# A change to a kernel

A Trainium2 kernel in Tile. Each change is traced through the code before it is run; then its result is given, and at the end why.

## The inputs

From the reference program:

~~~python
D_MODEL = 2048
BATCH = 1
SEQ = 256
DEPTH = 1
MEM_LEN = 256
ROPE_THETA = 500000.0
EPS = 1e-6
Q_BLOCK = 128
NEG = -1e30
NSA_HEADS = 16
NSA_KV_HEADS = 4
NSA_HPG = NSA_HEADS // NSA_KV_HEADS
NSA_DK = 96
NSA_DV = 64
NSA_ROT = NSA_DK // 4
CMP_BLOCK = 32
CMP_STRIDE = 16
SEL_BLOCK = 64
SEL_TOPK = 16
WINDOW = 512
MLA_HEADS = 16
MLA_NOPE = 64
MLA_ROPE = 32
MLA_DV = 64
MLA_Q_RANK = 512
MLA_KV_RANK = 256
XA_HEADS = 4
XA_DIM = 128
D_FF = 4 * D_MODEL
SPLITS = (NSA_HEADS * NSA_DK,
          NSA_KV_HEADS * NSA_DK, NSA_KV_HEADS * NSA_DV,
          NSA_KV_HEADS * NSA_DK, NSA_KV_HEADS * NSA_DV,
          NSA_KV_HEADS * NSA_DK, NSA_KV_HEADS * NSA_DV,
          NSA_HEADS * 3,
          MLA_Q_RANK, MLA_KV_RANK, MLA_ROPE,
          D_MODEL, D_MODEL)
D_IN = (NSA_HEADS * NSA_DK + 3 * NSA_KV_HEADS * (NSA_DK + NSA_DV) + NSA_HEADS * 3
        + MLA_Q_RANK + MLA_KV_RANK + MLA_ROPE + 2 * D_MODEL)
PLE_DIM = 256
HEAD_DIM = 128
ATTN_HEADS = 8
def setup_inputs(seed=0):
    out = dict(first_inputs(seed))
    for name, value in second_inputs(seed + 1).items():
        if name != "x":
            out[name + "_2"] = value
    return out
def setup_inputs(seed=0):
    import zlib
    import numpy as np
    out = dict(_drawn_inputs(seed))
    spreads = {}
    factors = {'g_mix': 7.244,
     'cmp_pos_k': 8.0,
     'cmp_pos_v': 8.0,
     'mla_g_q': 8.0,
     'mla_g_kv': 8.0,
     'g_xattn': 8.0,
     'g_mem': 8.0,
     'g_mlp': 2.667,
     'q_norm_2': 8.0,
     'k_norm_2': 8.0,
     'g_ret_2': 3.051,
     'g_ple_2': 22.522,
     'b_ple_gate_2': 200.0}
    for name, (base, spread) in spreads.items():
        noise = np.random.default_rng([zlib.crc32(name.encode()), seed]).standard_normal(out[name].shape)
        drawn = base * np.exp(spread * noise) if base else spread * noise
        out[name] = __import__('jax').numpy.asarray(drawn.astype(out[name].dtype))
    for name, factor in factors.items():
        out[name] = (out[name] * factor).astype(out[name].dtype)
    return out
~~~

## The kernel

This version passes the check below. Parts that the changes do not touch are left out, as marked.

~~~python
from contextlib import ExitStack
import numpy as np
import concourse.bass as bass
import concourse.tile as tile
from concourse import mybir
from concourse._compat import with_exitstack
F32 = mybir.dt.float32
F32R = mybir.dt.float32r
BF16 = mybir.dt.bfloat16
AF = mybir.ActivationFunctionType
ALU = mybir.AluOpType
AX = mybir.AxisListType
PSUM = bass.MemoryType.PSUM
T = 256
D = 2048
EPS = 1e-6
NEG = -1e30
NSA_ORDER = dict(q=0, kc=1536, vc=1920, ks=2176, vs=2560, kw=2816, vw=3200, g=3456)
C_MLA = 3504
# ... lines 20 to 23 left out
def _tables():
# ... lines 25 to 27 left out
    def rope(inv):
        ang = np.arange(T, dtype=f)[:, None] * inv.astype(f)[None, :]
        return [tok(np.cos(ang).astype(f)), tok(np.sin(ang).astype(f))]
# ... lines 31 to 58 left out
        self.w, self.row0, self.nkt, self.c, self.n = w, row0, nkt, c, n
        self.raw = None
class Plan:
    def __init__(self):
        self.ev = []
        self.pend = []
    def f(self, fn):
        self.ev.append(("f", fn))
# ... lines 67 to 75 left out
    def defer(self, n, fn):
        self.pend.append((n, fn))
    def flush(self):
        for _, g in self.pend:
            self.f(g)
        self.pend = []
    def merge(self, steps, filler, lead=0.0, frac=1.0):
        total = sum(e[0] == "p" for e in filler)
        done = at = 0
        n = len(steps)
        for i in range(n + 1):
            goal = total if i == n else min(total, (lead + i / n) * total * frac)
            while at < len(filler) and (done < goal or filler[at][0] == "f"):
                if filler[at][0] == "p":
                    done += 1
                self.ev.append(filler[at])
                at += 1
            if i < n:
                self.ev.append(("f", steps[i]))
        self.ev.extend(filler[at:])
def cut(c0, c1):
    n = c1 - c0
    full = n // 512
    rest = n - full * 512
    out = [(c0 + 512 * i, 512) for i in range(full)]
    if rest and rest < 256:
        full -= 1
        out = out[:full]
        a = (512 + rest) // 4 * 2
        out += [(c0 + 512 * full, a), (c0 + 512 * full + a, 512 + rest - a)]
    elif rest:
        out.append((c0 + 512 * full, rest))
    return out
@with_exitstack
def block_kernel(ctx: ExitStack, tc: tile.TileContext, ins, out):
    nc = tc.nc
    PE, ACT, DVE, POOL = nc.tensor, nc.scalar, nc.vector, nc.gpsimd
    R_BUFS, H_BUFS = 3, 4
    def w2(name):
        return ins[name][0]
    const = ctx.enter_context(tc.tile_pool(name="const", bufs=1))
# ... lines 117 to 120 left out
    rawp = ctx.enter_context(tc.tile_pool(name="rawp", bufs=R_BUFS))
    hlp = ctx.enter_context(tc.tile_pool(name="hlp", bufs=H_BUFS))
# ... lines 123 to 125 left out
    def slot(tag, shape, dt=F32):
        return big.tile(shape, dt, tag=tag, name=tag)
    def xpair(s):
        return (slot(f"x{s}h", [128, 16, 256], F32R), slot(f"x{s}l", [128, 16, 256], F32R))
    def t2(shape=(128, 512), dt=F32):
        return t2p.tile(list(shape), dt, tag="t2", name="t2")
    def t4(shape, dt=F32):
        return t4p.tile(list(shape), dt, tag="t4", name="t4")
    def sm(n):
        return smp.tile([128, 8], F32, tag="sm", name="sm")[:, :n]
    def mbank():
        return mp.tile([128, 512], F32, tag="m", name="m")
    tab = const.tile([128, TABLES.shape[1]], F32, name="tab")
    gcol = const.tile([128, N_GAIN], F32, name="gcol")
# ... lines 140 to 153 stand in the diff
        return tab[:, a:a + n]
    ident = tb("ident")
    def gain(name):
        i = GAINS.index(name)
        a = sum(GAIN_K[:i])
        return lambda kt: gcol[:, a + kt:a + kt + 1]
    def rsqrt(dst, ss, dim):
        ACT.activation(out=dst, in_=ss, func=AF.Sqrt, scale=1.0 / dim, bias=eps)
        DVE.reciprocal(out=dst, in_=dst)
    def split(hi, lo, src, g=None):
# ... lines 164 to 166 left out
        else:
            ACT.activation(out=hi, in_=src, func=AF.Copy, scale=g)
            DVE.scalar_tensor_tensor(
                out=lo, in0=src, scalar=g, in1=hi.bitcast(F32), op0=ALU.mult, op1=ALU.subtract)
    def fetch(ch):
        ch.raw = rawp.tile([128, 4, 512], F32, tag="raw", name="raw")
        nc.sync.dma_start(
# ... lines 174 to 184 stand in the diff
        chunks = []
        for e in pieces:
            if not chunks or chunks[-1] is not e[1]:
                chunks.append(e[1])
        assert len(set(map(id, chunks))) == len(chunks)
        st = dict(dma=0, conv=0, freed=0)
        ready = {}
        def dma_to(n):
            while st["dma"] < min(n, len(chunks)):
                fetch(chunks[st["dma"]])
                st["dma"] += 1
        def conv_to(n):
            while st["conv"] < min(n, len(pieces)):
                _, ch, k0, nk, _ = pieces[st["conv"]]
                ready[st["conv"]] = convert(ch, k0, nk)
                st["conv"] += 1
                if k0 + nk == ch.nkt:
                    st["freed"] += 1
                    dma_to(st["freed"] + R_BUFS)
        i = 0
        for e in events:
# ... lines 206 to 212 stand in the diff
                i += 1
    def linear(plan, w, kt_n, c0, c1, x, evac, row0=0, xk0=0, nb=None):
        blocks = nb or cut(c0, c1)
        for b, (c, n) in enumerate(blocks):
            acc = []
# ... lines 218 to 232 stand in the diff
                                PE.matmul(o, lhsT=xh[:, xk0 + kt, ts], rhs=lo[:, j, :n], start=False, stop=False)
                                PE.matmul(o, lhsT=xl[:, xk0 + kt, ts], rhs=hi[:, j, :n], start=False,
                                          stop=(kt == kt_n - 1))
                    plan.piece(ch, k0, nk, fn)
            plan.f(lambda b=b, c=c, n=n, acc=acc: evac(b, c - c0, n, [a[:, :n] for a in acc]))
    def to_T(src, x, kt0, nkt, g=None):
        for j0 in range(0, nkt, 2):
# ... lines 240 to 247 left out
            else:
                for j in range(m):
                    kt = kt0 + j0 + j
                    split(x[0][:, kt, :], x[1][:, kt, :], ps[:, j * 256:j * 256 + 256], g(kt))
    def square_sum(src, acc, junk):
        ACT.activation(out=junk, in_=src, func=AF.Square, accum_out=acc)
    def rope(eng, x1, x2, c1, s1, c2, s2, shape):
# ... lines 255 to 266 left out
        eng.tensor_tensor(out=x2, in0=x2, in1=b, op=ALU.add)
    def bc(ap, shape):
        return ap.to_broadcast(list(shape))
    def attend(units, scale):
        stt = {}
        def scores(u):
            U = units[u]
# ... lines 274 to 283 stand in the diff
            p = t2()
            for i in range(n):
                ACT.activation(out=p[:, i * nk:(i + 1) * nk], in_=ps[:, i * nk:(i + 1) * nk], func=AF.Exp,
                               scale=scale, bias=mx[:, i:i + 1], accum_out=sums[:, i:i + 1])
            stt[u] = (p, sums, nk, n)
        def turn(u):
            p, sums, nk, n = stt[u]
# ... lines 291 to 303 left out
        def values(u):
            U = units[u]
            pt, rs, nk, n = stt.pop(u)
# ... lines 307 to 309 left out
            for i in range(n):
                nb = nk // 128
# ... lines 312 to 315 left out
        steps = []
        for i in range(len(units) + 2):
# ... lines 318 to 323 left out
            if i < len(units):
                steps.append(("scores", i, lambda u=i: scores(u)))
        return steps
    main = Plan()
    S = {}
    x_d, mem_d = ins["x"], ins["mem"]
    rstd0, rq, rkv, rh1, rmem, rmlp = (keep(2) for _ in range(6))
# ... lines 331 to 367 stand in the diff
            self.key = key
        def __getitem__(self, i):
            return S[self.key][i]
    XA, XB = Pair("A"), Pair("B")
    def scaled_copy(dst, src, r):
        ACT.activation(out=dst, in_=src, func=AF.Copy, scale=r)
    def evac_m(b, c, n, ps):
        if b == 0:
            S["zm"] = [t4([128, 1024]) for _ in range(2)]
        for t in range(2):
            scaled_copy(S["zm"][t][:, c:c + n], ps[t], rstd0[:, t:t + 1])
    w_in = w2("w_in")
    linear(pl, w_in, 16, C_MLA, C_GA, XA, evac_m)
    cnt = 0
    for e in pl.ev:
# ... lines 383 to 405 stand in the diff
            rope(POOL, k[:, None, 0:16], k[:, None, 16:32], c[:, None, :], s[:, None, :], c[:, None, :],
                 s[:, None, :], (1, 16))
    def krope_T():
        ps = mbank()
        for t in range(2):
            PE.transpose(ps[0:32, t * 128:t * 128 + 128], S["zm"][t][:, 768:800], ident)
        S["krT"] = slot("bd", [128, 4, 4, 64])[0:32].rearrange("p a b c -> p (a b c)")[:, 0:256]
        DVE.tensor_copy(S["krT"], ps[0:32, 0:256])
    zn = {}
    def evac_z(b, c, n, ps):
        if b == 0:
            for t in range(2):
                zn[t] = slot(("xBh", "xBl")[t], [128, 3504])
# ... lines 419 to 432 stand in the diff
        for t in range(2):
            scaled_copy(S["qm"][:, t, c:c + n], ps[t], rq[:, t:t + 1])
        if b == 2:
            for t in range(2):
                q = S["qm"][:, t, :].rearrange("p (h d) -> p h d", d=96)
                cc = bc(tb("cos_b")[:, None, 16 * t:16 * t + 16], [128, 16, 16])
                sc = bc(tb("sin_b")[:, None, 16 * t:16 * t + 16], [128, 16, 16])
                rope(POOL, q[:, :, 64:80], q[:, :, 80:96], cc, sc, cc, sc, (16, 16))
    def evac_ukv(which):
        def fn(b, c, n, ps):
            if b == 0 and which == 0:
                S["kv"] = slot("Gb", [128, 2, 2, 1024])
            for t in range(2):
                scaled_copy(S["kv"][:, which, t, c:c + n], ps[t], rkv[:, t:t + 1])
# ... lines 447 to 451 left out
    sc96 = 96 ** -0.5
    qT, kT = {}, {}
    def heads_T(dst, src, width, heads):
        for i0 in range(0, heads, 2):
# ... lines 456 to 469 left out
        ps = mbank()
# ... lines 471 to 479 left out
    def tri_units(g, q_of, k_of, v_of, dv, evac_of):
        us = []
        for t, hs in ((0, (0, 1, 2, 3)), (1, (0, 1)), (1, (2, 3))):
            nk = 128 * (t + 1)
            us.append(dict(
                ent=lambda t=t, hs=hs, nk=nk: [
# ... lines 486 to 489 left out
    def mla_evac(g, t, hs):
        def fn(po, rs):
            if "ob" not in S:
                S["ob"] = slot("h1", [128, 2, 1024])
            n = len(hs)
            h = 4 * g + hs[0]
            o = S["ob"][:, t, h * 64:(h + n) * 64].rearrange("p (a b) -> p a b", a=n)
            DVE.tensor_tensor(out=o, in0=po, in1=bc(rs.unsqueeze(2), [128, n, 64]), op=ALU.mult)
        return fn
    units = []
    for g in range(4):
        us = tri_units(
            g, lambda g, i: qT[g][0:96, i, :], lambda g, i: kT[g][0:96, i, :],
# ... lines 503 to 526 stand in the diff
    cmp_sb = const.tile([128, 4, 16], F32, name="kccT")
    def cmp_load():
        a = slot("Gb", [128, 4096])
        S["w1k"] = a[0:96, 0:3072].rearrange("p (i j) -> p i j", j=96)
        S["w2k"] = a[0:96, 3072:3168]
        S["w2v"] = a[0:64, 3168:3232]
        ACT.dma_start(out=S["w1k"], in_=w2("cmp_w1_k").rearrange("(i d) j -> d i j", d=96))
# ... lines 534 to 537 left out
    def cmp_kT():
        S["kcT"] = t4([128, 4, 256])[0:96]
        heads_T(S["kcT"], lambda t, i: zn[t][:, N["kc"] + 96 * i:N["kc"] + 96 * i + 96], 96, 4)
    def cmp_vT():
        S["vcT"] = t4([128, 4, 256])[0:64]
        ps = mbank()
# ... lines 544 to 548 left out
        ACT.activation(out=vv[:, :, 0, :], in_=ps[0:64, :].rearrange("p (a b) -> p a b", a=2), func=AF.Copy)
        DVE.tensor_copy(vv[:, :, 1, :], ps[64:128, :].rearrange("p (a b) -> p a b", a=2))
    def cmp_mm(d, src, pos, wkey, quarter):
        if quarter == 0:
            S["cps"] = mbank()
        i0 = 8 * quarter
# ... lines 555 to 561 stand in the diff
    def gelu2(d, dst):
        x, y = t2([128, 512])[0:d, 0:60], t2([128, 512])[0:d, 0:60]
        DVE.tensor_copy(x, S["cps"][0:d, 0:60])
        DVE.tensor_tensor(out=y, in0=x, in1=x, op=ALU.mult)
        DVE.tensor_scalar(out=y, in0=y, scalar1=0.044715, scalar2=1.0, op0=ALU.mult, op1=ALU.add)
        DVE.tensor_tensor(out=y, in0=y, in1=x, op=ALU.mult)
        ACT.activation(out=y, in_=y, func=AF.Tanh, scale=float(np.sqrt(2.0 / np.pi)))
        DVE.scalar_tensor_tensor(out=dst, in0=y, scalar=1.0, in1=x, op0=ALU.add, op1=ALU.mult)
# ... lines 570 to 574 left out
        ps = mbank()
        PE.matmul(ps[0:96, 0:60], lhsT=S["w2k"], rhs=S["g2k"], start=True, stop=True)
        DVE.memset(cmp_sb, 0.0)
        DVE.tensor_scalar(out=cmp_sb[0:96, :, 0:15], in0=ps[0:96, 0:60].rearrange("p (a b) -> p a b", a=4),
                          scalar1=0.5, scalar2=None, op0=ALU.mult)
# ... lines 580 to 588 left out
        ps = mbank()
# ... lines 590 to 608 left out
        ps = mbank()
# ... lines 610 to 621 left out
        DVE.tensor_reduce(out=mx, in_=s8, axis=AX.X, op=ALU.max)
        POOL.tensor_tensor(out=s8, in0=s8, in1=bc(mx.unsqueeze(2), [128, 8, 16]), op=ALU.subtract)
# ... lines 624 to 627 left out
        DVE.tensor_reduce(out=sums, in_=pc[:, :, :, 0:16].rearrange("p t h c -> p (t h) c"), axis=AX.X, op=ALU.add)
        DVE.tensor_scalar(out=sums, in0=sums, scalar1=1e-30, scalar2=None, op0=ALU.max)
        DVE.reciprocal(out=sums, in_=sums)
        DVE.tensor_tensor(out=sums.rearrange("p (t h) -> p t h", t=2), in0=sums.rearrange("p (t h) -> p t h", t=2),
                          in1=gv[:, :, 4 * g:4 * g + 4, 0], op=ALU.mult)
        S["cs", g] = sums
    def cmp_turn(g):
        ps = mbank()
# ... lines 636 to 642 left out
        ps = mbank()
# ... lines 644 to 652 left out
    def nsa_evac(kind):
        def of(g, t, hs):
            def fn(po, rs):
                n = len(hs)
                h = 4 * g + hs[0]
                DVE.tensor_tensor(out=rs, in0=rs, in1=gv[:, t, h:h + n, 1 + kind], op=ALU.mult)
                o = S["oa"][:, t, h * 64:(h + n) * 64].rearrange("p (a b) -> p a b", a=n)
                tmp = t2()[:, :n * 64].rearrange("p (a b) -> p a b", a=n)
                DVE.tensor_tensor(out=tmp, in0=po, in1=bc(rs.unsqueeze(2), [128, n, 64]), op=ALU.mult)
                POOL.tensor_tensor(out=o, in0=o, in1=tmp, op=ALU.add)
            return fn
        return of
    gates = Plan()
    def evac_gate(which):
        tag = ("Ga", "Gb")[which]
        def fn(b, c, n, ps):
            if b == 0:
                S[tag] = slot(tag, [128, 2, 2048])
            for t in range(2):
                scaled_copy(S[tag][:, t, c:c + n], ps[t], rstd0[:, t:t + 1])
# ... lines 673 to 681 stand in the diff
    steps += [cmp_v2, cmp_v3]
    units = []
    for g in range(4):
        for kind, vo in ((0, N["vs"]), (1, N["vw"])):
            units += tri_units(
# ... lines 687 to 691 left out
    for kind, u, fn in attend(units, sc96):
        g = u // 6
        if u % 6 == 0 and kind == "scores":
            inserted.append(lambda g=g: cmp_scores(g))
        inserted.append(fn)
        if u % 6 == 0 and kind == "turn":
            inserted.append(lambda g=g: cmp_turn(g))
# ... lines 699 to 717 stand in the diff
    def evac_o(which, n):
        tag = ("Ga", "Gb")[which]
        def fn(b, c, w, ps):
            for t in range(2):
                a = t2()
                DVE.tensor_tensor(out=a, in0=ps[t], in1=S[tag][:, t, 512 * n:512 * n + 512], op=ALU.mult)
                if which == 1:
                    mix[n, t] = a
                else:
                    POOL.tensor_tensor(out=mix[n, t], in0=mix[n, t], in1=a, op=ALU.add)
        return fn
    def mixed_T(n):
        if n == 0:
            S["A2"] = xpair("A")
        to_T(lambda t, j: mix[n, t][:, 128 * j:128 * j + 128], S["A2"], 4 * n, 4)
    for n in range(4):
# ... lines 734 to 740 stand in the diff
        for t in range(2):
            h[t] = slot(f"h{t}", [128, 2048])
            nc.sync.dma_start(out=h[t], in_=x_d[128 * t:128 * t + 128, :])
    def acc_h(c, n, ps, scale=None):
        for t in range(2):
            o = h[t][:, c:c + n]
            if scale is None:
                DVE.tensor_tensor(out=o, in0=ps[t], in1=o, op=ALU.add)
            else:
                DVE.scalar_tensor_tensor(out=o, in0=ps[t], scalar=scale[:, t:t + 1], in1=o, op0=ALU.mult, op1=ALU.add)
    def h_stat(n, ss):
        for t in range(2):
            square_sum(h[t][:, 512 * n:512 * n + 512], ss[:, 4 * t + n:4 * t + n + 1], t2())
    def h_rstd(dst, ss):
        a = sm(2)
        DVE.tensor_reduce(out=a, in_=ss.rearrange("p (t n) -> p t n", t=2), axis=AX.X, op=ALU.add)
        rsqrt(dst, a, D)
    def h_T(n, key, sl, g):
# ... lines 759 to 781 stand in the diff
        S["mem"] = slot("Gb", [128, 2, 2048])
        nc.sync.dma_start(out=S["mem"], in_=mem_d.rearrange("(t p) d -> p t d", p=128))
    def mem_stat():
        ss = sm(8)
        for t in range(2):
# ... lines 787 to 793 left out
        for kt in range(2 * i, 2 * i + 2):
# ... lines 795 to 807 left out
    def evac_x(key, r):
        def fn(b, c, n, ps):
            if key == "qx":
                S["xg"] = slot("Gb", [128, 4, 2, 512])
            i = ("qx", "kx", "vx").index(key)
            S[key] = [S["xg"][:, i, t, :] for t in range(2)]
            for t in range(2):
                scaled_copy(S[key][t], ps[t], r[:, t:t + 1])
# ... lines 816 to 819 left out
    main.pend = []
# ... lines 821 to 828 left out
        S[dst] = t4([128, 4, 256])
# ... lines 830 to 832 left out
    ev = kv.ev
# ... lines 834 to 838 left out
    def x_evac(t, hs):
        def fn(po, rs):
            S["ox", t] = S["xg"][:, 3, t, :]
            n = len(hs)
            o = S["ox", t][:, hs[0] * 128:(hs[0] + n) * 128].rearrange("p (a b) -> p a b", a=n)
            DVE.tensor_tensor(out=o, in0=po, in1=bc(rs.unsqueeze(2), [128, n, 128]), op=ALU.mult)
        return fn
    units = []
    for t, hs in ((0, (0, 1)), (1, (0, 1)), (0, (2, 3)), (1, (2, 3))):
        units.append(dict(
            ent=lambda t=t, hs=hs: [(S["qxT"][:, i, t * 128:t * 128 + 128], S["kxT"][:, i, :], 256, False) for i in hs],
# ... lines 850 to 852 left out
    ev = kv.ev
# ... lines 854 to 856 left out
    main.merge([s[2] for s in xs if s[0] != "values"], ev[2:])
    for s in xs:
        if s[0] == "values":
            main.f(s[2])
    def x_oT():
        a = slot("Ga", [128, 2, 4, 256], F32R)
# ... lines 863 to 875 stand in the diff
        def fn(b, c, n, ps):
            for t in range(2):
                r, q = t2(), t2()
                ACT.activation(out=r, in_=ps[t], func=AF.Relu)
                DVE.scalar_tensor_tensor(out=q, in0=ps[t], scalar=0.0, in1=r, op0=ALU.max, op1=ALU.mult)
                hid[t] = q
                hid[j, t] = q
        return fn
    def hid_T(j, sl):
        if j % 4 == 0:
            S["HID"] = xpair(sl)
        src = [hid[j, 0], hid[j, 1]]
        to_T(lambda t, i: src[t][:, 128 * i:128 * i + 128], S["HID"], 4 * (j % 4), 4)
    gfb = {}
    def load_gf():
        gfb[0] = slot("Ga", [128, 2048])
        nc.sync.dma_start(out=gfb[0], in_=ins["g_final"].partition_broadcast(128))
    ssf = keep(8)
# ... lines 894 to 913 stand in the diff
            main.defer(2, lambda j=j: hid_T(j, "A"))
            if j == 12:
                main.f(load_gf)
# ... lines 917 to 927 stand in the diff
            POOL.tensor_scalar(out=h[t], in0=h[t], scalar1=r_a[:, t:t + 1], scalar2=None, op0=ALU.mult)
    def qk_tables():
        for i, nm in enumerate(("q_norm_2", "k_norm_2")):
            g = t2([128, 512])[:, 0:128]
            nc.sync.dma_start(out=g, in_=ins[nm].partition_broadcast(128))
# ... lines 933 to 941 left out
    def evac_z2(b, c, n, ps):
# ... lines 943 to 945 left out
        for t in range(2):
            scaled_copy(z2[t][:, c:c + n], ps[t], r_b[:, t:t + 1])
    def evac_zr(b, c, n, ps):
        if b == 0:
            zr[0] = slot("Ga", [128, 2, 2048])
            zr[1] = slot("Gb", [128, 2, 2048])
# ... lines 952 to 965 stand in the diff
    z2p = Plan()
    linear(z2p, w_in2, 16, 0, 3072, XH3, evac_z2)
    z2p.pend = main.pend
# ... lines 969 to 975 stand in the diff
            n_p += 1
# ... lines 977 to 989 stand in the diff
        k = t4([128, 4, 256])
        heads_T(k, lambda t, i: z2[t][:, 1024 + (4 * g + i) * 128:1024 + (4 * g + i) * 128 + 128], 128, 4)
        qT[g], kT[g] = q, k
    def moba_evac(g, t, hs):
        def fn(po, rs):
            n = len(hs)
            hh = 4 * g + hs[0]
            o = z2[t][:, hh * 128:(hh + n) * 128].rearrange("p (a b) -> p a b", a=n)
            DVE.tensor_tensor(out=o, in0=po, in1=bc(rs.unsqueeze(2), [128, n, 128]), op=ALU.mult)
        return fn
    units = []
# ... lines 1001 to 1023 left out
        ps = mbank()
# ... lines 1025 to 1029 left out
        DVE.scalar_tensor_tensor(out=a[:, 0:256], in0=ps[:, 0:256], scalar=sx, in1=dec[:, 0:256],
                                 op0=ALU.mult, op1=ALU.mult)
        DVE.scalar_tensor_tensor(out=a[:, 256:384], in0=ps[:, 256:384], scalar=sx, in1=dec[:, 0:128],
                                 op0=ALU.mult, op1=ALU.mult)
# ... lines 1034 to 1061 left out
    def b2_oT(which, half):
        if "O2" not in S:
            S["O2"] = xpair("B")
        src = (lambda t: z2[t]) if which == 0 else (lambda t: zr[0][:, t, :])
        g = None
        if which:
            gr = gain("g_ret_2")
            g = lambda kt: gr(kt - 8)
        to_T(lambda t, j: src(t)[:, 512 * half + 128 * j:512 * half + 128 * j + 128], S["O2"], 8 * which + 4 * half, 4, g)
# ... lines 1071 to 1078 left out
    ret_steps = [lambda: ret_prep(0), lambda: ret_scores(0)]
    for hh in range(8):
        if hh == 3:
            ret_steps.append(lambda: ret_prep(1))
        if hh < 7:
            ret_steps.append(lambda hh=hh: ret_scores(hh + 1))
# ... lines 1085 to 1099 stand in the diff
        def fn(b, c, n, ps):
            for t in range(2):
                sg[t] = sg[j, t] = t2()
                ACT.activation(out=sg[j, t], in_=ps[t], func=AF.Silu, scale=rffn[:, t:t + 1])
        return fn
    def evac_up(j):
        def fn(b, c, n, ps):
            for t in range(2):
                q = sg[j, t]
                DVE.scalar_tensor_tensor(out=q, in0=ps[t], scalar=rffn[:, t:t + 1], in1=q, op0=ALU.mult, op1=ALU.mult)
                hid[j, t] = q
# ... lines 1111 to 1121 left out
    for hb, nj in enumerate((4, 4, 3)):
        for j in range(4 * hb, 4 * hb + nj):
            linear(main, w2("w_gate_2"), 16, 0, 0, XH4, evac_gate2(j), nb=[(512 * j, 512)])
            linear(main, w2("w_up_2"), 16, 0, 0, XH4, evac_up(j), nb=[(512 * j, 512)])
            main.defer(2, lambda j=j: hid_T(j, "B"))
        if hb < 2:
            linear(main, w2("w_down_2"), 16, 0, 2048, XHID, lambda b, c, n, ps: acc_h(c, n, ps), row0=2048 * hb)
# ... lines 1129 to 1151 stand in the diff
    "w_in", "cmp_w1_k", "cmp_w2_k", "cmp_w1_v", "cmp_w2_v", "mla_w_uq", "mla_w_uk", "mla_w_uv", "w_o_nsa", "w_o_mla",
    "w_out", "xa_wq", "xa_wkv", "xa_wo", "w_ff1", "w_ff2", "w_in_2", "w_o_2", "w_gate_2", "w_up_2", "w_down_2",
    "w_ple_gate_2", "w_ple_proj_2",
]
def host_layout(inputs):
# ... lines 1157 to 1182 left out
~~~

## The check

Each version is built for the chip and then run in the instruction-level simulator with its race detector on. The run must end, and the outputs must be finite and agree with the reference within bounds. A version can fail by a data race, a semaphore race, a deadlock, NaN or inf, wrong values, a read of memory that it has not written, or a refusal by the build. The simulator fills memory that was never written with NaN and refuses most reads of bytes that still belong to an earlier tile. Tile gives a tile its slot at its first write; tiles of one tag take their slots in the order in which the code first writes them, while other ready work may be reordered; a deadlock over slots is found when the kernel is built.

## Change 1, to the kernel above

~~~diff
--- before.py
+++ after.py
@@ -140,14 +140,14 @@
     posk = const.tile([96, 32], F32, name="posk")
     posv = const.tile([64, 32], F32, name="posv")
     identb = const.tile([128, 128], BF16, name="identb")
-    maskb = const.tile([128, 128], BF16, name="maskb")
+    maskb = const.tile([128, 2, 512], BF16, name="maskb")
     eps = const.tile([128, 1], F32, name="eps")
-    stat = const.tile([128, 160], F32, name="stat")
+    stat = const.tile([128, 192], F32, name="stat")
     stat_at = [0]
     def keep(n):
         a = stat_at[0]
         stat_at[0] += n
-        assert stat_at[0] <= 160
+        assert stat_at[0] <= 192
         return stat[:, a:a + n]
     def tb(name):
         a, n = TAB_AT[name]
@@ -174,11 +174,11 @@
             out=ch.raw[:, :ch.nkt, :ch.n],
             in_=ch.w[ch.row0:ch.row0 + 128 * ch.nkt, ch.c:ch.c + ch.n].rearrange("(k p) n -> p k n", p=128))
     def convert(ch, k0, nk):
-        hi = hlp.tile([128, 2, 512], F32R, tag="hi", name="hi")
-        lo = hlp.tile([128, 2, 512], F32R, tag="lo", name="lo")
+        hi, lo = (hlp.tile([128, 1024], F32R, tag=a, name=a)[:, :nk * ch.n].rearrange("p (k n) -> p k n", n=ch.n)
+                  for a in ("hi", "lo"))
         src = ch.raw[:, k0:k0 + nk, :ch.n]
-        ACT.activation(out=hi[:, :nk, :ch.n], in_=src, func=AF.Copy)
-        DVE.tensor_tensor(out=lo[:, :nk, :ch.n], in0=src, in1=hi[:, :nk, :ch.n].bitcast(F32), op=ALU.subtract)
+        ACT.activation(out=hi, in_=src, func=AF.Copy)
+        DVE.tensor_tensor(out=lo, in0=src, in1=hi.bitcast(F32), op=ALU.subtract)
         return hi, lo
     def run(events):
         pieces = [e for e in events if e[0] == "p"]
@@ -206,7 +206,7 @@
             if e[0] == "f":
                 e[1]()
             elif e[0] == "start":
-                dma_to(R_BUFS)
+                dma_to(e[1])
             else:
                 conv_to(i + 3)
                 e[4](*ready.pop(i))
@@ -218,15 +218,16 @@
             for k in range(0, kt_n, 4):
                 m = min(4, kt_n - k)
                 ch = Chunk(w, row0 + 128 * k, m, c, n)
-                for k0 in range(0, m, 2):
-                    nk = min(2, m - k0)
+                step = 4 if n <= 256 else 2
+                for k0 in range(0, m, step):
+                    nk = min(step, m - k0)
                     def fn(hi, lo, k=k, k0=k0, nk=nk, n=n, acc=acc):
                         if not acc:
                             acc.extend(accp.tile([128, 512], F32, tag="acc", name="acc") for _ in range(2))
                         xh, xl = x[0], x[1]
-                        for j in range(nk):
-                            kt = k + k0 + j
-                            for t in range(2):
+                        for t in range(2):
+                            for j in range(nk):
+                                kt = k + k0 + j
                                 o = acc[t][:, :n]
                                 ts = slice(t * 128, t * 128 + 128)
                                 PE.matmul(o, lhsT=xh[:, xk0 + kt, ts], rhs=hi[:, j, :n], start=(kt == 0), stop=False)
@@ -274,10 +275,12 @@
             ent = U["ent"]()
             nk, n = ent[0][2], len(ent)
             ps = mbank()
-            for i, (lhsT, rhs, _, causal) in enumerate(ent):
-                PE.matmul(ps[:, i * nk:(i + 1) * nk], lhsT=lhsT, rhs=rhs, start=True, stop=not causal)
-                if causal:
-                    PE.matmul(ps[:, (i + 1) * nk - 128:(i + 1) * nk], lhsT=identb, rhs=maskb, start=False, stop=True)
+            causal = ent[0][3]
+            if causal:
+                PE.matmul(ps, lhsT=identb, rhs=maskb[:, nk // 128 - 1, :], start=True, stop=False)
+            for i, (lhsT, rhs, _, _) in enumerate(ent):
+                PE.matmul(ps[:, i * nk:(i + 1) * nk], lhsT=lhsT, rhs=rhs, start=not causal,
+                          stop=not causal or i == n - 1)
             mx, sums = sm(n), sm(n)
             DVE.tensor_reduce(out=mx, in_=ps[:, :n * nk].rearrange("p (a b) -> p a b", a=n), axis=AX.X, op=ALU.max)
             DVE.tensor_scalar(out=mx, in0=mx, scalar1=-scale, scalar2=None, op0=ALU.mult)
@@ -331,37 +334,51 @@
     r2mlp = keep(2)
     ss8 = keep(8)
     gsig = keep(96)
+    def load_xt(k0, nk):
+        nc.sync.dma_start(
+            out=S["xT"][:, k0:k0 + nk, :],
+            in_=ins["x_t"][128 * k0:128 * (k0 + nk), :].rearrange("(k p) t -> p k t", p=128))
     def start():
         ACT.dma_start(out=gcol, in_=ins["gain_cols"])
         S["xT"] = slot("Ga", [128, 16, 256])
-        for i in range(4):
-            ACT.dma_start(
-                out=S["xT"][:, 4 * i:4 * i + 4, :],
-                in_=ins["x_t"][512 * i:512 * i + 512, :].rearrange("(k p) t -> p k t", p=128))
+        S["A"] = xpair("A")
+        S["x0"] = slot("Gb", [128, 2, 2048])
+        DVE.memset(eps, EPS)
+        load_xt(0, 2)
+    def start2():
+        load_xt(2, 2)
+    def start3():
+        load_xt(4, 4)
+        load_xt(8, 8)
+    def start4():
+        nc.sync.dma_start(out=S["x0"], in_=x_d.rearrange("(t p) d -> p t d", p=128))
         ACT.dma_start(out=tab, in_=ins["tables"])
         ACT.dma_start(out=posk, in_=ins["pos_k_t"])
         ACT.dma_start(out=posv, in_=ins["pos_v_t"])
-        DVE.memset(eps, EPS)
-        S["x0"] = slot("Gb", [128, 2, 2048])
-    def start2():
-        nc.sync.dma_start(out=S["x0"], in_=x_d.rearrange("(t p) d -> p t d", p=128))
-        S["A"] = xpair("A")
     def x_split(i):
         g = gain("g_mix")
-        for kt in range(4 * i, 4 * i + 4):
+        for kt in range(2 * i, 2 * i + 2):
             split(S["A"][0][:, kt, :], S["A"][1][:, kt, :], S["xT"][:, kt, :], g(kt))
     def x_stat():
         DVE.tensor_copy(identb, ident)
-        DVE.tensor_copy(maskb, tb("mask"))
+        DVE.memset(maskb, 0.0)
+        for i in range(4):
+            DVE.tensor_copy(maskb[:, 0, 128 * i:128 * i + 128], tb("mask"))
+        for i in (1, 3):
+            DVE.tensor_copy(maskb[:, 1, 128 * i:128 * i + 128], tb("mask"))
         ss = sm(2)
         junk = slot("h0", [128, 2048])
         for t in range(2):
             square_sum(S["x0"][:, t, :], ss[:, t:t + 1], junk)
         rsqrt(rstd0, ss, D)
     main.f(start)
-    main.ev.append(("start",))
+    main.ev.append(("start", 1))
     main.f(start2)
     main.f(lambda: x_split(0))
+    main.ev.append(("start", 2))
+    main.f(start3)
+    main.ev.append(("start", 3))
+    main.f(start4)
     pl = Plan()
     class Pair:
         def __init__(self, key):
@@ -383,23 +400,28 @@
         main.ev.append(e)
         if e[0] == "p":
             cnt += 1
-            if cnt in (1, 2, 3):
+            if cnt < 8:
                 main.f(lambda i=cnt: x_split(i))
-            if cnt == 5:
+            if cnt == 6:
                 main.f(x_stat)
-    def mla_stat():
-        ssq, ssk = sm(2), sm(2)
-        for t in range(2):
-            square_sum(S["zm"][t][:, 0:512], ssq[:, t:t + 1], t2())
-            square_sum(S["zm"][t][:, 512:768], ssk[:, t:t + 1], t2()[:, :256])
-        rsqrt(rq, ssq, 512)
-        rsqrt(rkv, ssk, 256)
-        cq = slot("h0", [128, 2, 4, 256], F32R)
-        ck = slot("h1", [128, 2, 2, 256], F32R)
-        S["cq"] = (cq[:, 0], cq[:, 1])
-        S["ckv"] = (ck[:, 0], ck[:, 1])
-        to_T(lambda t, j: S["zm"][t][:, 128 * j:128 * j + 128], S["cq"], 0, 4, gain("mla_g_q"))
-        to_T(lambda t, j: S["zm"][t][:, 512 + 128 * j:640 + 128 * j], S["ckv"], 0, 2, gain("mla_g_kv"))
+    def mla_T(which, j):
+        zm = S["zm"]
+        if which == 0:
+            if j == 0:
+                a = slot("h0", [128, 2, 4, 256], F32R)
+                S["cq"] = (a[:, 0], a[:, 1])
+            to_T(lambda t, i: zm[t][:, 128 * (j + i):128 * (j + i) + 128], S["cq"], j, 2, gain("mla_g_q"))
+        else:
+            a = slot("h1", [128, 2, 2, 256], F32R)
+            S["ckv"] = (a[:, 0], a[:, 1])
+            to_T(lambda t, i: zm[t][:, 512 + 128 * i:640 + 128 * i], S["ckv"], 0, 2, gain("mla_g_kv"))
+    def mla_stat(which):
+        w = (512, 256)[which]
+        ss = sm(2)
+        for t in range(2):
+            square_sum(S["zm"][t][:, 512 * which:512 * which + w], ss[:, t:t + 1], t2()[:, :w])
+        rsqrt((rq, rkv)[which], ss, w)
+    def krope():
         for t in range(2):
             k = S["zm"][t][:, 768:800]
             c, s = tb("cos_b")[:, 16 * t:16 * t + 16], tb("sin_b")[:, 16 * t:16 * t + 16]
@@ -419,14 +441,15 @@
         for t in range(2):
             scaled_copy(zn[t][:, c:c + n], ps[t], rstd0[:, t:t + 1])
     zp = Plan()
-    linear(zp, w_in, 16, 0, C_MLA, XA, evac_z)
+    linear(zp, w_in, 16, 0, C_MLA, XA, evac_z, nb=cut(1536, C_MLA) + cut(0, 1536))
     first = [i for i, e in enumerate(zp.ev) if e[0] == "f"][0] + 1
     z_first, z_rest = zp.ev[:first], zp.ev[first:]
-    main.ev.append(z_first[0])
-    main.f(mla_stat)
-    main.ev.append(z_first[1])
-    main.f(krope_T)
-    main.ev.extend(z_first[2:])
+    main.f(krope)
+    for i, fn in enumerate((lambda: mla_T(0, 0), lambda: mla_T(0, 2), lambda: mla_T(1, 0), lambda: mla_stat(0),
+                            lambda: mla_stat(1), krope_T)):
+        main.ev.append(z_first[i])
+        main.f(fn)
+    main.ev.extend(z_first[6:])
     def evac_uq(b, c, n, ps):
         if b == 0:
             S["qm"] = slot("Ga", [128, 2, 1536])
@@ -503,24 +526,27 @@
             lambda g, i, k: S["kv"][:, 1, k, (4 * g + i) * 64:(4 * g + i) * 64 + 64], 64, mla_evac)
         us[0]["prep"] = lambda g=g: mla_prep(g)
         units += us
-    main.merge([s[2] for s in attend(units, sc96)], z_rest)
     N = NSA_ORDER
-    def nsa_rope():
+    def nsa_rope_k():
         for t in range(2):
             c = tb("cos_a")[:, 12 * t:12 * t + 12]
             s = tb("sin_a")[:, 12 * t:12 * t + 12]
             k = zn[t][:, N["kc"]:N["kc"] + 1920].rearrange("p (a c) -> p a c", c=640)[:, :, 0:384]
             k = k.rearrange("p a (g d) -> p a g d", d=96)
             sh = [128, 3, 4, 12]
-            rope(POOL, k[:, :, :, 0:12], k[:, :, :, 12:24], bc(c[:, None, None, :], sh), bc(s[:, None, None, :], sh),
-                 bc(c[:, None, None, :], sh), bc(s[:, None, None, :], sh), (3, 4, 12))
-        for t in range(2):
-            c = tb("cos_a")[:, 12 * t:12 * t + 12]
-            s = tb("sin_a")[:, 12 * t:12 * t + 12]
+            c, s = bc(c[:, None, None, :], sh), bc(s[:, None, None, :], sh)
+            rope(POOL, k[:, :, :, 0:12], k[:, :, :, 12:24], c, s, c, s, (3, 4, 12))
+    evs = [i for i, e in enumerate(z_rest) if e[0] == "f"]
+    z_rest.insert(evs[2] + 1, ("f", nsa_rope_k))
+    main.merge([s[2] for s in attend(units, sc96)], z_rest)
+    def nsa_rope_q():
+        for t in range(2):
             q = zn[t][:, 0:1536].rearrange("p (h d) -> p h d", d=96)
             sh = [128, 16, 12]
-            rope(POOL, q[:, :, 0:12], q[:, :, 12:24], bc(c[:, None, :], sh), bc(s[:, None, :], sh),
-                 bc(c[:, None, :], sh), bc(s[:, None, :], sh), (16, 12))
+            c = bc(tb("cos_a")[:, None, 12 * t:12 * t + 12], sh)
+            s = bc(tb("sin_a")[:, None, 12 * t:12 * t + 12], sh)
+            rope(POOL, q[:, :, 0:12], q[:, :, 12:24], c, s, c, s, (16, 12))
+    def nsa_gate():
         for t in range(2):
             ACT.activation(out=gsig[:, 48 * t:48 * t + 48], in_=zn[t][:, N["g"]:N["g"] + 48], func=AF.Sigmoid)
     gv = gsig.rearrange("p (t h s) -> p t h s", t=2, s=3)
@@ -555,7 +581,7 @@
         kp = t2([128, 8, 4, 15])[0:d]
         c0, s0 = i0 // 16, i0 % 16
         win = S[src].rearrange("p g (c s) -> p s g c", s=16)[:, s0:s0 + 8, :, c0:c0 + 15]
-        POOL.tensor_tensor(out=kp, in0=win, in1=bc(pos[:, i0:i0 + 8].unsqueeze(2).unsqueeze(3), [d, 8, 4, 15]), op=ALU.add)
+        DVE.tensor_tensor(out=kp, in0=win, in1=bc(pos[:, i0:i0 + 8].unsqueeze(2).unsqueeze(3), [d, 8, 4, 15]), op=ALU.add)
         for i in range(8):
             PE.matmul(S["cps"][0:d, 0:60], lhsT=S[wkey][:, i0 + i, :],
                       rhs=kp[:, i].rearrange("p a b -> p (a b)"), start=(i0 + i == 0), stop=(i0 + i == 31))
@@ -673,9 +699,9 @@
         return fn
     linear(gates, w_in, 16, C_GA, C_GB, XA, evac_gate(0))
     linear(gates, w_in, 16, C_GB, 8400, XA, evac_gate(1))
-    tail = len(gates.ev) - 3
+    tail = len(gates.ev) - 5
     g_body, g_tail = gates.ev[:tail], gates.ev[tail:]
-    steps = [nsa_rope, cmp_load, cmp_kT, cmp_vT]
+    steps = [cmp_load, nsa_rope_q, cmp_kT, nsa_gate, cmp_vT]
     steps += [lambda i=i: cmp_mm(96, "kcT", posk, "w1k", i) for i in range(4)]
     steps += [cmp_k2, cmp_k3]
     steps += [lambda i=i: cmp_mm(64, "vcT", posv, "w1v", i) for i in range(4)]
@@ -699,19 +725,23 @@
         if u % 6 == 1 and kind == "scores":
             inserted.append(lambda g=g: cmp_values(g))
     main.merge(steps + inserted, g_body)
-    def oT(which, key):
+    def oT(which, key, j0):
         if "O" not in S:
             S["O"] = xpair("B")
         src = S[key]
-        to_T(lambda t, j: src[:, t, 128 * j:128 * j + 128], S["O"], 8 * which, 8)
-    main.f(lambda: oT(1, "ob"))
-    main.ev.extend(g_tail)
-    def gate_sig(n):
-        for tag in ("Ga", "Gb"):
-            for t in range(2):
-                a = S[tag][:, t, 512 * n:512 * n + 512]
-                ACT.activation(out=a, in_=a, func=AF.Sigmoid)
-    main.f(lambda: (oT(0, "oa"), gate_sig(0)))
+        to_T(lambda t, j: src[:, t, 128 * (j0 + j):128 * (j0 + j) + 128], S["O"], 8 * which + j0, 4)
+    def gate_sig(which, n):
+        tag = ("Ga", "Gb")[which]
+        for t in range(2):
+            a = S[tag][:, t, 512 * n:512 * n + 512]
+            ACT.activation(out=a, in_=a, func=AF.Sigmoid)
+    for e, fn in zip(g_tail, (lambda: oT(1, "ob", 0), lambda: oT(1, "ob", 4), lambda: oT(0, "oa", 0),
+                              lambda: oT(0, "oa", 4), None)):
+        main.ev.append(e)
+        if fn:
+            main.f(fn)
+    main.defer(1, lambda: gate_sig(1, 0))
+    main.defer(2, lambda: gate_sig(0, 0))
     XO = Pair("O")
     mix = {}
     S_m = {}
@@ -734,7 +764,8 @@
         linear(main, w2("w_o_mla"), 8, 0, 0, XO, evac_o(1, n), xk0=8, nb=[(512 * n, 512)])
         linear(main, w2("w_o_nsa"), 8, 0, 0, XO, evac_o(0, n), xk0=0, nb=[(512 * n, 512)])
         if n < 3:
-            main.f(lambda n=n: gate_sig(n + 1))
+            main.defer(1, lambda n=n: gate_sig(1, n + 1))
+            main.defer(3, lambda n=n: gate_sig(0, n + 1))
         main.defer(2, lambda n=n: mixed_T(n))
     h = {}
     def load_h():
@@ -759,23 +790,20 @@
         if n == 0:
             S[key] = xpair(sl)
         to_T(lambda t, j: h[t][:, 512 * n + 128 * j:512 * n + 128 * j + 128], S[key], 4 * n, 4, g)
-    def after_h(plan, key, sl, gname, dst, lag=2):
-        def make(scale=None):
-            def evac(b, c, n, ps):
-                acc_h(c, n, ps, scale)
-                h_stat(b, ss8)
-                if b == 3:
-                    h_rstd(dst, ss8)
-            return evac
-        return make
-    def linear_h(plan, w, kt_n, x, evac, turn, **kw):
+    def linear_h(plan, w, kt_n, x, acc, turn, stat, fin, lag=(2, 2, 2, 2), slag=(3, 3, 3, 4), **kw):
         for n in range(4):
-            linear(plan, w, kt_n, 0, 0, x, lambda b, c, m, ps, n=n: evac(n, 512 * n, m, ps), nb=[(512 * n, 512)], **kw)
-            plan.defer(2, lambda n=n: turn(n))
+            linear(plan, w, kt_n, 0, 0, x, lambda b, c, m, ps, n=n: acc(n, 512 * n, m, ps), nb=[(512 * n, 512)], **kw)
+            plan.defer(lag[n], lambda n=n: turn(n))
+            plan.defer(slag[n], lambda n=n: stat(n))
+        plan.defer(max(lag[3], slag[3]) + 1, fin)
+    def plain(n, c, m, ps):
+        acc_h(c, m, ps)
+    def stat8(n):
+        h_stat(n, ss8)
     main.f(load_h)
     X2 = Pair("A2")
-    ev1 = after_h(main, "H1", "B", "g_xattn", rh1)()
-    linear_h(main, w2("w_out"), 16, X2, ev1, lambda n: h_T(n, "H1", "B", gain("g_xattn")))
+    linear_h(main, w2("w_out"), 16, X2, plain, lambda n: h_T(n, "H1", "B", gain("g_xattn")), stat8,
+             lambda: h_rstd(rh1, ss8))
     def mem_load():
         S["memT"] = slot("Ga", [128, 16, 256])
         nc.sync.dma_start(out=S["memT"], in_=ins["mem_t"].rearrange("(k p) t -> p k t", p=128))
@@ -863,13 +891,12 @@
         S["XO"] = (a[:, 0], a[:, 1])
         to_T(lambda t, j: S["ox", t][:, 128 * j:128 * j + 128], S["XO"], 0, 4)
     main.f(x_oT)
-    ev2 = after_h(main, "H2", "B", "g_mlp", rmlp)()
     XXO = Pair("XO")
-    def ev2b(n, c, m, ps):
-        ev2(n, c, m, ps)
-        if n == 3:
-            DVE.tensor_tensor(out=r2mlp, in0=rmlp, in1=rmlp, op=ALU.mult)
-    linear_h(main, w2("xa_wo"), 4, XXO, ev2b, lambda n: h_T(n, "H2", "B", gain("g_mlp")))
+    def fin2():
+        h_rstd(rmlp, ss8)
+        DVE.tensor_tensor(out=r2mlp, in0=rmlp, in1=rmlp, op=ALU.mult)
+    linear_h(main, w2("xa_wo"), 4, XXO, plain, lambda n: h_T(n, "H2", "B", gain("g_mlp")), stat8, fin2,
+             lag=(2, 3, 4, 5), slag=(7, 8, 9, 10))
     XH2, XHID = Pair("H2"), Pair("HID")
     hid = {}
     def evac_ff1(j):
@@ -894,20 +921,23 @@
     r_a, r_b = keep(2), keep(2)
     def evac_last(n, c, m, ps):
         acc_h(c, m, ps, r2mlp)
+    def turn_last(n):
+        h_T(n, "H3", "B", gain("g_mix_2"))
+        h_stat(n, ssf)
+    def stat_last(n):
         h_stat(n, ss8)
         for t in range(2):
-            a = h[t][:, c:c + m]
-            POOL.tensor_tensor(out=a, in0=a, in1=gfb[0][:, c:c + m], op=ALU.mult)
-        h_stat(n, ssf)
-        if n == 3:
-            a, b = sm(2), sm(2)
-            DVE.tensor_reduce(out=a, in_=ss8.rearrange("p (t n) -> p t n", t=2), axis=AX.X, op=ALU.add)
-            DVE.tensor_reduce(out=b, in_=ssf.rearrange("p (t n) -> p t n", t=2), axis=AX.X, op=ALU.add)
-            rsqrt(r_a, a, D)
-            DVE.tensor_tensor(out=b, in0=b, in1=r_a, op=ALU.mult)
-            DVE.tensor_tensor(out=b, in0=b, in1=r_a, op=ALU.mult)
-            rsqrt(r_b, b, D)
-            DVE.tensor_tensor(out=r_b, in0=r_b, in1=r_a, op=ALU.mult)
+            a = h[t][:, 512 * n:512 * n + 512]
+            POOL.tensor_tensor(out=a, in0=a, in1=gfb[0][:, 512 * n:512 * n + 512], op=ALU.mult)
+    def fin_last():
+        a, b = sm(2), sm(2)
+        DVE.tensor_reduce(out=a, in_=ss8.rearrange("p (t n) -> p t n", t=2), axis=AX.X, op=ALU.add)
+        DVE.tensor_reduce(out=b, in_=ssf.rearrange("p (t n) -> p t n", t=2), axis=AX.X, op=ALU.add)
+        rsqrt(r_a, a, D)
+        DVE.tensor_tensor(out=b, in0=b, in1=r_a, op=ALU.mult)
+        DVE.tensor_tensor(out=b, in0=b, in1=r_a, op=ALU.mult)
+        rsqrt(r_b, b, D)
+        DVE.tensor_tensor(out=r_b, in0=r_b, in1=r_a, op=ALU.mult)
     for hb in range(4):
         for j in range(4 * hb, 4 * hb + 4):
             linear(main, w2("w_ff1"), 16, 0, 0, XH2, evac_ff1(j), nb=[(512 * j, 512)])
@@ -917,11 +947,11 @@
         if hb < 3:
             linear(main, w2("w_ff2"), 16, 0, 2048, XHID, lambda b, c, n, ps: acc_h(c, n, ps, r2mlp), row0=2048 * hb)
         else:
-            linear_h(main, w2("w_ff2"), 16, XHID, evac_last, lambda n: h_T(n, "H3", "B", gain("g_mix_2")),
-                     row0=2048 * hb)
+            linear_h(main, w2("w_ff2"), 16, XHID, evac_last, turn_last, stat_last, fin_last,
+                     lag=(3, 3, 3, 3), slag=(1, 1, 1, 1), row0=2048 * hb)
     XH3 = Pair("H3")
     z2, zr = {}, {}
-    ssq = keep(8)
+    ssqk = keep(32)
     qkt = {}
     def x1_final():
         for t in range(2):
@@ -952,14 +982,19 @@
         for t in range(2):
             scaled_copy(zr[c // 2048][:, t, c % 2048:c % 2048 + n], ps[t], r_b[:, t:t + 1])
     qk = {}
+    def qk_sq(i, t, a):
+        z = z2[t][:, 1024 * i + 512 * a:1024 * i + 512 * a + 512]
+        S["sq", i, t, a] = t2()
+        POOL.tensor_tensor(out=S["sq", i, t, a], in0=z, in1=z, op=ALU.mult)
+    def qk_sum(i, t, a):
+        sq = S["sq", i, t, a].rearrange("p (h d) -> p h d", d=128)
+        o = 8 * (2 * i + t) + 4 * a
+        DVE.tensor_reduce(out=ssqk[:, o:o + 4], in_=sq, axis=AX.X, op=ALU.add)
+    def qk_rsqrt(i):
+        rsqrt(ssqk[:, 16 * i:16 * i + 16], ssqk[:, 16 * i:16 * i + 16], 128)
     def qk_norm(i, t):
         z = z2[t][:, 1024 * i:1024 * i + 1024].rearrange("p (h d) -> p h d", d=128)
-        ss = sm(8)
-        for a in range(2):
-            sq = t2([128, 4, 128])
-            POOL.tensor_tensor(out=sq, in0=z[:, 4 * a:4 * a + 4], in1=z[:, 4 * a:4 * a + 4], op=ALU.mult)
-            DVE.tensor_reduce(out=ss[:, 4 * a:4 * a + 4], in_=sq, axis=AX.X, op=ALU.add)
-        rsqrt(ss, ss, 128)
+        ss = ssqk[:, 8 * (2 * i + t):8 * (2 * i + t) + 8]
         DVE.tensor_tensor(out=z, in0=z, in1=bc(ss.unsqueeze(2), [128, 8, 128]), op=ALU.mult)
         c1, s1, c2, s2 = (bc(qkt[i][:, t, k_][:, None, :], [128, 8, 64]) for k_ in range(4))
         rope(POOL, z[:, :, 0:64], z[:, :, 64:128], c1, s1, c2, s2, (8, 64))
@@ -969,7 +1004,21 @@
     main.pend = []
     pend = z2p.pend
     n_p = 0
-    qn = [(0, 0), (0, 1), (1, 0), (1, 1)]
+    at_piece = {}
+    def when(p, fn, *a):
+        at_piece.setdefault(p, []).append(lambda: fn(*a))
+    when(7, qk_tables)
+    when(11, x1_final)
+    for i in range(2):
+        p = 9 + 16 * i
+        for a in range(2):
+            when(p + 8 * a, qk_sq, i, 0, a)
+            when(p + 8 * a + 1, qk_sq, i, 1, a)
+            when(p + 8 * a + 3, qk_sum, i, 0, a)
+            when(p + 8 * a + 4, qk_sum, i, 1, a)
+        when(p + 13, qk_rsqrt, i)
+        when(p + 14, qk_norm, i, 0)
+        when(p + 19, qk_norm, i, 1)
     for e in z2p.ev:
         main.ev.append(e)
         if e[0] == "p":
@@ -977,13 +1026,8 @@
             for n, g in pend:
                 if n == n_p:
                     main.f(g)
-            if n_p == 8:
-                main.f(qk_tables)
-            if n_p == 10:
-                main.f(x1_final)
-            if n_p in (18, 20, 35, 38):
-                a = qn.pop(0)
-                main.f(lambda a=a: qk_norm(*a))
+            for fn in at_piece.get(n_p, ()):
+                main.f(fn)
     def moba_prep(g):
         q = t4([128, 4, 256])
         heads_T(q, lambda t, i: z2[t][:, (4 * g + i) * 128:(4 * g + i) * 128 + 128], 128, 4)
@@ -1085,15 +1129,15 @@
         ret_steps.append(lambda hh=hh: ret_values(hh))
     main.merge(ret_steps, late)
     main.f(lambda: b2_oT(0, 0))
-    main.f(lambda: b2_oT(0, 1))
+    main.defer(1, lambda: b2_oT(0, 1))
     main.f(silu_rg)
     main.f(ret_gate)
     rffn, rple = keep(2), keep(2)
     XO2 = Pair("O2")
-    ev3 = after_h(main, "H4", "A", "g_ffn_2", rffn)()
-    main.defer(1, lambda: b2_oT(1, 0))
-    main.defer(2, lambda: b2_oT(1, 1))
-    linear_h(main, w2("w_o_2"), 16, XO2, ev3, lambda n: h_T(n, "H4", "A", gain("g_ffn_2")))
+    main.defer(3, lambda: b2_oT(1, 0))
+    main.defer(5, lambda: b2_oT(1, 1))
+    linear_h(main, w2("w_o_2"), 16, XO2, plain, lambda n: h_T(n, "H4", "A", gain("g_ffn_2")), stat8,
+             lambda: h_rstd(rffn, ss8))
     XH4 = Pair("H4")
     sg = {}
     def evac_gate2(j):
@@ -1129,23 +1173,30 @@
         else:
             main.f(load_b)
             main.defer(16, split_p)
-            ev4 = after_h(main, "H5", "A", "g_ple_2", rple)()
-            linear_h(main, w2("w_down_2"), 12, XHID, ev4, lambda n: h_T(n, "H5", "A", gain("g_ple_2")), row0=2048 * hb)
+            linear_h(main, w2("w_down_2"), 12, XHID, plain, lambda n: h_T(n, "H5", "A", gain("g_ple_2")), stat8,
+                     lambda: h_rstd(rple, ss8), row0=2048 * hb)
     def evac_pp(b, c, n, ps):
         for t in range(2):
             ACT.activation(out=S["pp"][:, t, c:c + n], in_=ps[t], func=AF.Copy)
     linear(main, w2("w_ple_proj_2"), 2, 0, 2048, Pair("pT"), evac_pp)
-    def evac_out(b, c, n, ps):
-        for t in range(2):
-            u = t2()[:, :n]
-            DVE.scalar_tensor_tensor(out=u, in0=ps[t], scalar=rple[:, t:t + 1], in1=S["bb"][:, c:c + n],
-                                     op0=ALU.mult, op1=ALU.add)
+    res = {}
+    def evac_out(n):
+        def fn(b, c, w, ps):
+            for t in range(2):
+                u = res[n, t] = t2()[:, :w]
+                DVE.scalar_tensor_tensor(out=u, in0=ps[t], scalar=rple[:, t:t + 1], in1=S["bb"][:, n:n + w],
+                                         op0=ALU.mult, op1=ALU.add)
+        return fn
+    def finish(n, w):
+        for t in range(2):
+            u = res[n, t]
             ACT.activation(out=u, in_=u, func=AF.Sigmoid)
-            DVE.tensor_tensor(out=u, in0=u, in1=S["pp"][:, t, c:c + n], op=ALU.mult)
-            DVE.tensor_tensor(out=u, in0=u, in1=h[t][:, c:c + n], op=ALU.add)
-            nc.sync.dma_start(out=out[128 * t:128 * t + 128, c:c + n], in_=u)
-    linear(main, w2("w_ple_gate_2"), 16, 0, 2048, Pair("H5"), evac_out,
-           nb=[(0, 512), (512, 512), (1024, 512), (1536, 256), (1792, 256)])
+            DVE.tensor_tensor(out=u, in0=u, in1=S["pp"][:, t, n:n + w], op=ALU.mult)
+            DVE.tensor_tensor(out=u, in0=u, in1=h[t][:, n:n + w], op=ALU.add)
+            nc.sync.dma_start(out=out[128 * t:128 * t + 128, n:n + w], in_=u)
+    for n, w in ((0, 512), (512, 512), (1024, 512), (1536, 256), (1792, 256)):
+        linear(main, w2("w_ple_gate_2"), 16, 0, 0, Pair("H5"), evac_out(n), nb=[(n, w)])
+        main.defer(1, lambda n=n, w=w: finish(n, w))
     main.flush()
     run(main.ev)
 _WEIGHTS = [
~~~

### Trace

1. The diff, in order.
- `maskb` becomes [128,2,512] BF16 and `stat` 192 wide.
- `convert` uses flat 1024-wide `hi`/`lo` tiles; `start` events carry a count.
- `linear` takes four k-tiles per piece when n<=256 and loops t outside j.
- `scores` writes the mask first, over the whole bank.
- Start-up loads and `x_split` are re-cut; MLA work is split into `mla_T`, `mla_stat`, `krope`.
- `evac_z` takes k/v columns first; the NSA rope is split; `cmp_mm` moves its add to DVE.
- `oT` and `gate_sig` are split, and `gate_sig` is deferred.
- `linear_h` defers turn, stat and fin; the last `w_ff2` evacuation is split.
- `qk_norm` becomes sq, sum, rsqrt and norm at set pieces; the output tail goes to `finish`.

2. Does `stat` hold? The visible keeps are 12+2+8+96+8+4+8+4=142 before. The old assert capped everything at 160, so the hidden keeps are at most 18. `ssqk` adds 24: at most 184, under 192. SBUF grows by 1792+128 bytes per partition; the total cannot be formed.

3. Do the flat tiles fit? n=512 gives nk=2, 1024 elements. n=256 gives nk=4, 1024. n=288 and 432 take step 2: 576 and 864. `k0 + nk == ch.nkt` still holds at the last piece of a chunk, so raw slots are fetched on time. With t outside, `start=(kt == 0)` and the stop still hit each `acc[t]` once. The two accumulators come from separate `tile()` calls, so each has its own bank. This closes.

4. Are the masked scores right? The units in `tri_units` are nk=128 with n=4 and nk=256 with n=2, 512 columns each. Index `nk // 128 - 1` gives 0 or 1. Plane 0 holds the mask in all four blocks; plane 1 in blocks 1 and 3, the last 128 of each 256, after `DVE.memset(maskb, 0.0)`. The mask matmul with start=True covers the whole bank and sets the bits; the later matmuls with start=False add on all 128 rows. The Trainium skill's PSUM page says a matmul without `first_mm` adds where the bit is set, and that `last_mm` has no observable effect on hardware, so the single stop is harmless there. Cross-attention units have causal False and keep start=True on disjoint columns, with no later accumulation. The entries of `tri_units` and the MoBA units are left out; nothing printed mixes flags within a unit.

5. Is x ready? `start` loads kt 0-1, `start2` 2-3, `start3` 4-7 and 8-15. `x_split(0)` does kt 0,1; after piece cnt it does kt 2cnt, 2cnt+1. The first block (n=512) has 8 pieces of two k-tiles; piece 8 needs 14,15, split after piece 7. `x_stat` runs after piece 6, behind the emission of `tab` and `x0` in `start4`, and writes `rstd0` before `evac_m` after piece 8. `eps` and `gcol` are issued in `start`. The prefetch of three chunks is complete before the first `conv_to`.

6. MLA: `krope` follows both `evac_m` blocks. The first z block has 8 pieces, so indices 0 to 5 exist and the remaining two plus the evac follow. `mla_T(0,0)` allocates `h0`; `mla_T(0,2)` writes kt 2,3 from columns 256 on with gain by kt. Squares cover 0:512 and 512:768. `rq` and `rkv` are written before the uq and ukv evacuations.

7. Column order: `cut(1536,3504)` gives three of 512 and one of 432. `c - c0` has c0=0, so `zn` columns are absolute, and b==0 still allocates. In `z_rest`, `evs[2]` is the evac of 3072..3503, so `nsa_rope_k` reads 1536..3455 already written. The q blocks finish before the merge ends, and `nsa_rope_q` comes after. Could its rope temporaries lock a pool among live attention tiles? Their tag and the pool sizes are left out; nothing printed shows a cycle.

8. `cmp_mm` on DVE takes SBUF inputs starting at partition 0, three free dims: legal. `nsa_gate` precedes every reader of `gv`.

9. Gate tail: the last gate block is 8 pieces and an evac, so the last five events are four pieces and the evac. Four `oT` calls cover kt 8-15 then 0-7. `zn`'s reads were all emitted before `xpair("B")` is rewritten. `gate_sig(1,0)` falls after piece 1 and `gate_sig(0,0)` after piece 2; their users evacuate after pieces 4 and 8. Later ones at pieces 1 and 3 precede pieces 4 and 8.

10. `linear_h` timing, hardest at `xa_wo` with two pieces per block. Turns land after: n=0, its own next two pieces; n=2, ff1 piece 2; n=3, ff1 piece 5. ff1 needs kt 8 at piece 5 and kt 12 at piece 7. Stats land at ff1 pieces 1, 4, 7, 10 and fin at 11; `r2mlp` is first used in `w_ff2`, and h is unchanged until then. For `w_down_2`, stats end at the fourth `ple_proj` piece, fin at gate piece 1, the evac at piece 8. For `w_o_2`, kt 4, 8 and 12 are needed at pieces 3, 5, 7 and turned after 1, 3, 5. For `w_out`, fin is five pieces into a plan whose hand-over lines are left out.

11. Last `w_ff2`: stat at piece 1 takes the raw square sum and multiplies by `gfb`; turn at 3 transposes the product and sums it; fin at 4 precedes the z2 evac after piece 8 and `x1_final` at 11.

12. qk: z2 columns 0-511 are evacuated after piece 8, squared at 9 and 10, summed at 12 and 13; 512-1023 after 16, squared at 17, 18, summed at 20, 21; rsqrt 22, norm 23 and 28. For i=1 the same 16 later, last 44 of 48 pieces. Offsets 8*(2i+t)+4a match the norm's slice. At most two squares are live, so no new ring cycle is visible.

13. Output: `finish` comes one piece after each evac, and `flush` runs the last. `res[n, t]` keys are distinct.

14. No fault follows from the printed lines. The riskiest new access is the late `h_T(3)` write into `H2`, closed by lag 5 against piece 7. What remains open is slot pressure in `t2` and the hidden hand-over of `main.pend`. The forecast is a pass.

Verdict before the run: it passes the check (chance of passing: 75 in 100).

### Result

The version passed the check.

## Why change 1 passed

A near version read memory that it had not written, or went out of bounds:

~~~text
RuntimeError: Attempt to read data for sbuf tensor stat_91 (id: 13) accessed memory that's uninitialized
~~~

From that version to this one:

~~~diff
--- before.py
+++ after.py
@@ -280,5 +280,6 @@
                 PE.matmul(ps, lhsT=identb, rhs=maskb[:, nk // 128 - 1, :], start=True, stop=False)
             for i, (lhsT, rhs, _, _) in enumerate(ent):
-                PE.matmul(ps[:, i * nk:(i + 1) * nk], lhsT=lhsT, rhs=rhs, start=not causal, stop=True)
+                PE.matmul(ps[:, i * nk:(i + 1) * nk], lhsT=lhsT, rhs=rhs, start=not causal,
+                          stop=not causal or i == n - 1)
             mx, sums = sm(n), sm(n)
             DVE.tensor_reduce(out=mx, in_=ps[:, :n * nk].rearrange("p (a b) -> p a b", a=n), axis=AX.X, op=ALU.max)
@@ -402,5 +403,5 @@
             if cnt < 8:
                 main.f(lambda i=cnt: x_split(i))
-            if cnt == 9:
+            if cnt == 6:
                 main.f(x_stat)
     def mla_T(which, j):
~~~

The most fragile place is when `rstd0` is written. `linear(pl, w_in, 16, C_MLA, C_GA, XA, evac_m)` spans 800 columns, so `cut` gives blocks of 512 and 288. Each block has eight pieces of two k-tiles, and the first `evac_m` event comes right after piece 8. It runs `scaled_copy(..., rstd0[:, t:t + 1])`, which reads a slice of `stat` as the scale. Only `x_stat` writes that slice, through `rsqrt(rstd0, ss, D)`.

The passing line is `if cnt == 6:`, which puts `x_stat` ahead of that evacuation. The near version had `if cnt == 9:`. There the evac of block 0 was emitted before piece 9, so the read came before any write in the code. Tile orders a read behind writes traced earlier, so nothing could supply the value.

The message names tensor `stat_91` as uninitialized. It does not name the reading instruction, so `evac_m` is the likely reader. The deciding rule comes from the check and the message: memory never written may as a rule not be read as an activation's scale. The order comes from the code.

The other hunk only moves `stop`. The Trainium skill's PSUM page says `last_mm` has no observable effect on hardware, and that hunk cannot leave `stat` unwritten.

The trace in hindsight. The forecast was right. Step 5 decided it: it places `x_stat` after piece 6 and says it "writes `rstd0` before `evac_m` after piece 8", exactly the order the near version broke. Step 14 instead names the late `h_T(3)` write as the riskiest access; its count of lag 5 against piece 7 is correct.

The pass settles, for build and simulator, the open doubts over `t2` slot pressure, the rope temporaries of step 7 and the hand-over of `main.pend`. Those rested on left-out lines, as did the hidden keeps in step 2 and the units in step 4.

To carry over. When a statistic's computation is moved to a chosen piece count, count the pieces of the first block and check that its writer is emitted before that block's evacuation, which reads it as a scale.
